# A change to a kernel

A Trainium2 kernel in raw Bass. Each change is traced through the code before it is run; then its result is given, and at the end why.

## The inputs

From the reference program:

~~~python
D_MODEL = 1024
BATCH = 1
SEQ = 256
DEPTH = 1
D_MIX = D_MODEL
D_CONV = D_MIX // 2
CONV_GROUPS = 8
D_GLA = D_MIX - D_CONV
GLA_HEADS = 4
HEAD_V = D_GLA // GLA_HEADS
HEAD_K = HEAD_V // 2
D_GLA_K = GLA_HEADS * HEAD_K
GATE_RANK = 16
GATE_NORMALIZER = 16.0
CHUNK = 64
D_FF = 2816
CONV_WIDTH = 3
EPS = 1e-6
SPLIT_SIZES = (D_CONV, D_CONV, D_CONV,
               D_GLA_K, D_GLA_K, D_GLA, D_GLA,
               GATE_RANK, GATE_RANK)
D_IN = sum(SPLIT_SIZES)
QBLK = 128
P_DIM = 256
MLA_HEADS = 8
Q_LORA = 256
KV_LORA = 128
NOPE_D = 64
ROPE_D = 32
V_D = 64
ROPE_THETA = 10000.0
ML_HEADS = 4
ML_HD = 128
ML_W = ML_HEADS * ML_HD
CONV_K = 4
MIX_W = MLA_HEADS * V_D + ML_W
IN_W = Q_LORA + KV_LORA + ROPE_D + ML_W + ML_W + ML_HEADS + ML_HEADS
N_GROUPS = 4
EXPERTS_PER_GROUP = 8
N_EXPERTS = N_GROUPS * EXPERTS_PER_GROUP
TOP_K = 2
D_EXPERT = 256
MOE_BLK = 128
_drawn_inputs = setup_inputs
def setup_inputs(seed=0):
    out = dict(first_inputs(seed))
    for name, value in second_inputs(seed + 1).items():
        if name != "x":
            out[name + "_2"] = value
    return out
def setup_inputs(seed=0):
    import zlib
    import numpy as np
    out = dict(_drawn_inputs(seed))
    spreads = {}
    factors = {'gate_bias_fwd': 2.871,
     'gate_bias_bwd': 2.804,
     'q_norm_g_2': 8.0,
     'kv_norm_g_2': 7.984,
     'conv_b_2': 3.882,
     'b_igate_2': 64.0,
     'mh_norm_g_2': 13.791,
     'ml_skip_2': 24.863,
     'b_router_group_2': 64.0,
     'b_router_expert_2': 42.057,
     'norm_ple_g_2': 64.0,
     'norm_ffn_g_2': 6.189}
    for name, (base, spread) in spreads.items():
        noise = np.random.default_rng([zlib.crc32(name.encode()), seed]).standard_normal(out[name].shape)
        drawn = base * np.exp(spread * noise) if base else spread * noise
        out[name] = jnp.asarray(drawn.astype(out[name].dtype))
    for name, factor in factors.items():
        out[name] = (out[name] * factor).astype(out[name].dtype)
    return out
~~~

## The kernel

This version passes the check below. Parts that the changes do not touch are left out, as marked.

~~~python
from contextlib import ExitStack
import numpy as np
import concourse.bass as bass
from concourse import mybir
F32 = mybir.dt.float32
F32R = mybir.dt.float32r
BF16 = mybir.dt.bfloat16
I32 = mybir.dt.int32
ALU = mybir.AluOpType
ACT = mybir.ActivationFunctionType
AX = mybir.AxisListType.X
P = 128
SEQ = 256
TB = SEQ // P
D = 1024
KD = D // P
# ... lines 17 to 19 left out
CH = 64
# ... lines 21 to 50 left out
def build(nc, a, out):
    with ExitStack() as ctx:
        sems = {}
        STEPS = {
# ... lines 55 to 61 stand in the diff
                         ("pw_done", 4), ("half_back", 1)),
            "act_mix1": (("lr_ready", 1), ("q_ready", 1), ("ln_ready", 1), ("k_ready", 1), ("v_ready", 2),
# ... lines 64 to 68 left out
                         ("floor_ready", 1), ("raw_ready", 3), ("wexp_ready", 1), ("raw_late", 3), ("wexp_late", 3),
                         ("mv_ready", 2), ("e_ready", 6), ("pT_ready", 1), ("ple_turned", 2)),
# ... lines 71 to 84 stand in the diff
                          ("pw_ready", 4)),
        }
        shared = {}
        for group, steps in STEPS.items():
            base = 0
            for step, count in steps:
                shared[step] = (group, base)
                base += count
        def at(name, n):
            return n + shared[name][1] if name in shared else n
        def sig(name):
            name = shared[name][0] if name in shared else name
            if name not in sems:
                sems[name] = ctx.enter_context(nc.semaphore(name))
            return sems[name]
        def sb(name, shape, dt=F32):
            return ctx.enter_context(nc.sbuf_tensor(name, shape, dt))
        ps = ctx.enter_context(nc.psum_tensor("ps", [P, 8, 512], F32))
        x_tok = sb("x_tok", [P, TB, D])
        hh_at = -(-nc.sbuf_base // 32) * 32
        hh = sb("hh", [P, 2 * TB * D])
        hn = hh[:, 0:TB * D].rearrange("p (b d) -> p b d", b=TB)
        hT = hh[:, TB * D:2 * TB * D].rearrange("p (k t) -> p k t", k=KD)
# ... lines 108 to 124 left out
        stat = sb("stat", [P, 64])
        small = sb("small", [P, 48])
        cw = sb("cw", [P, 132])[:]
        arena_at = -(-nc.sbuf_base // 32) * 32
        NAR = 19072 - (arena_at // 4 + 19072) % 8
        arena = sb("arena", [P, NAR])
# ... lines 131 to 133 left out
        def rounded(name, base, word, n):
            return nc.alloc_sbuf_tensor_at(name, [P, n], F32R, offset=base + 4 * word).ap()
# ... lines 136 to 140 left out
        off = [0]
        def take(n):
            o = off[0]
            off[0] += n
            assert off[0] <= NAR, off
            return arena[:, o:o + n]
        def v3(t, a_):
            return t.rearrange("p (a b) -> p a b", a=a_)
# ... lines 149 to 182 left out
        h1 = [v3(rounded("h1_high", junk_at, 0, 2 * D), KD), v3(rounded("h1_low", hh_at, 0, 2 * D), KD)]
        y1 = [v3(rounded("y1_high", arena_at, NAR - UNIT, 2 * D), KD), v3(rounded("y1_low", hh_at, 2 * D, 2 * D), KD)]
        off[0] = 0
        iot0 = take(SEQ + CAP + 1)
        iot = iot0[:, 1:]
        ustrict = take(P)
# ... lines 189 to 192 left out
        quarter = v3(take(32), 2)
        pos = take(2)
        off[0] += -off[0] % 8
# ... lines 196 to 204 stand in the diff
        PTOK = off[0] - 512
        frow3 = tmpP.rearrange("p a b c -> p (a b c)")[0:44, 0:3 * P].rearrange("r (t c) -> r t c", t=3)
        FRONT = NAR - 4 * UNIT
        assert off[0] <= FRONT
        off[0] = FRONT
# ... lines 210 to 213 left out
        KEEP = off[0]
        assert (arena_at // 4 + KEEP) % 8 == 0
        w_up_parts = rounded("w_up_parts", arena_at, KEEP, 8192).rearrange("p (c part k n) -> p c part k n", c=4, part=2, k=KD)
        w_up_hl = [w_up_parts[:, :, part] for part in range(2)]
        uact_hl = [v4(t, 2, 2) for t in split_pair("uact", arena_at, KEEP + 8192, 1024)]
        hT_hl = [v3(t, KD) for t in split_pair("hT", W_at, 0, 2048)]
# ... lines 220 to 222 left out
        off[0] = KEEP
        csq = take(256)
        nmax, rsum = (v3(take(16), TB) for _ in range(2))
        off[0] += 16
        off[0] += 208
# ... lines 228 to 237 left out
        kTa = v3(take(2048), A_HEADS)
        assert off[0] <= KEEP + UNIT
# ... lines 240 to 246 stand in the diff
        off[0] = KEEP + 2 * UNIT
        szT = v3(take(1024), 4)
# ... lines 249 to 251 left out
        assert off[0] <= NAR
        off[0] = FRONT
        qTa = v3(take(2048), A_HEADS)
        v2 = v4(take(TB * A_HEADS * (VD + 1)), TB, A_HEADS)
        gat = v3(take(3 * 256), 3)
        assert off[0] <= KEEP
# ... lines 258 to 262 left out
        SA = ((0, 0, 4, 4), (1, 0, 2, 6), (1, 2, 2, 7), (0, 4, 4, 5), (1, 4, 2, 0), (1, 6, 2, 1))
        ST = ((0, 0, 2), (0, 2, 2), (1, 0, 4), (0, 4, 2), (0, 6, 2), (1, 4, 4))
        ST_BANK = (3, 7, 0, 1, 3, 7)
        PV = ((0, 0, 4), (0, 1, 5), (1, 0, 6), (1, 1, 7))
# ... lines 267 to 285 left out
        off[0] = ROUTE
# ... lines 287 to 339 left out
        def par_c(name, i, n=1):
            c = col[name] + i
            return par[:, c:c + n]
# ... lines 343 to 384 left out
        OUT_PARTS = ((0, 0, 512, 5), (1, 0, 512, 7), (0, 512, 1024, 4), (1, 512, 768, 6), (1, 768, 1024, 0))
# ... lines 386 to 405 left out
        KV_AT = (((5, 0), (1, 0), (5, 256)), ((0, 0), (6, 0), (0, 256)))
# ... lines 407 to 410 left out
        def _(sp):
# ... lines 412 to 523 left out
            for b, half, name, count in ((0, 1, "out_half", 1), (0, 0, "out_half", 2), (1, 0, "out_ready", 1), (1, 1, "out_half", 3)):
                sp.wait_ge(sig(name), count)
                o = slice(512 * half, 512 * half + 512)
                sp.dma_start(out[0, b * P:(b + 1) * P, o], hn[:, b, o]).then_inc(sig("stored"), 16)
            sp.wait_ge(sig("stored"), 64)
        @block.gpsimd
        def _(pool):
# ... lines 531 to 539 left out
            pool.affine_select(out=ident[:], in_=ident[:], compare_op=ALU.not_equal, fill=1.0, base=0,
                               pattern=[[-1, P]], channel_multiplier=1).then_inc(sig("ident_ready"), 1)
            pool.memset(rmask.rearrange("p (c t) -> p c t", t=CH)[:, :, 0:1], 0.0).then_inc(sig("rmask_ready"), 1)
            pool.affine_select(out=mask2[:, 0, :], in_=mask2[:, 0, :], compare_op=ALU.is_ge, fill=0.0, base=0,
                               pattern=[[1, P]], channel_multiplier=-1).then_inc(sig("mask_cut"), 1)
            pool.affine_select(out=mask2[:, 1, :], in_=mask2[:, 1, :], compare_op=ALU.is_ge, fill=0.0, base=0,
                               pattern=[[-1, P]], channel_multiplier=1).then_inc(sig("mask_cut"), 1)
            pool.wait_ge(sig("mask_cut"), 2)
            pool.affine_select(out=mask2[:, :, 0:CH], in_=mask2[:, :, 0:CH], compare_op=ALU.is_ge, fill=0.0,
                               base=CH - 1, pattern=[[0, 2], [0, CH]], channel_multiplier=-1).then_inc(sig("mask_cut"), 1)
            pool.affine_select(out=mask2[:, :, CH:P], in_=mask2[:, :, CH:P], compare_op=ALU.is_ge, fill=0.0,
                               base=-CH, pattern=[[0, 2], [0, CH]], channel_multiplier=1).then_inc(sig("mask_cut"), 1)
            pool.wait_ge(sig("dense_high"), 1)
            pool.tensor_tensor(piece(panel_hl(0)[1], 0, 0), piece(panel(0), 0, 0),
                               piece(panel_hl(0)[0], 0, 0).bitcast(F32), ALU.subtract).then_inc(sig("q_low"), 1)
# ... lines 555 to 561 stand in the diff
            for i in range(ROPE // 2):
                inv = float(np.float32(1.0) / np.float32(np.float32(THETA) ** (np.float32(2 * i) / np.float32(ROPE))))
                pool.memset(invf[:, i:i + 1], inv).then_inc(sig("cleared2"), 1)
                n += 1
                pool.wait_ge(sig("cleared2"), n)
# ... lines 567 to 585 stand in the diff
            pool.memset(mrow[0:1, P:3 * P], NEG).then_inc(sig("mask_built"), 1)
            pool.wait_ge(sig("down_high"), 2 * (NPAIR - 1) + 1)
            pool.tensor_tensor(last_dn[1][0], DN[0][:, 0], last_dn[0][0].bitcast(F32), ALU.subtract).then_inc(sig("last_low"), 1)
            pool.wait_ge(sig("last_low"), at("last_low", 1))
            pool.wait_ge(sig("mlp_done"), 1)
            pool.memset(xmT[:, :, 0:3], 0.0).then_inc(sig("edges_ready"), 1)
# ... lines 592 to 598 stand in the diff
                o = (slice(None), slice(2 * q, 2 * q + 2))
                pool.wait_ge(sig("dense_high"), 32 + 8 + n + 1)
                pool.tensor_tensor(wo_low[h][o], PAN[4 + h][o], wo_part(h, q).bitcast(F32), ALU.subtract).then_inc(sig("dense_rest"), 1)
# ... lines 602 to 610 left out
            pool.tensor_tensor(xcT[:], xcT[:], par_c("ml_skip_2", 0, 4).unsqueeze(2).broadcast_to([P, 4, SEQ]), ALU.mult)                .then_inc(sig("gates_folded"), 1)
            pool.tensor_tensor(szT[:], szT[:], par_c("mh_norm_g_2", 0, 4).unsqueeze(2).broadcast_to([P, 4, SEQ]), ALU.mult)                .then_inc(sig("gates_folded"), 1)
# ... lines 613 to 622 left out
            for b in range(TB):
                pool.wait_ge(sig("std_ready"), 2 * 4 + b + 1)
                pool.tensor_scalar(stat[:, 16 + b:17 + b], stat[:, 16 + b:17 + b], EPS, None, ALU.add).then_inc(sig("step_clear"), 1)
                pool.wait_ge(sig("step_clear"), 4 + b)
                pool.tensor_tensor(stat[:, 18 + b:19 + b], stat[:, 16 + b:17 + b], minus_half, ALU.pow).then_inc(sig("rple_ready"), 1)
            for b in range(TB):
                pool.wait_ge(sig("sum_ready"), b + 1)
                pool.tensor_tensor(stat[:, 22 + b:23 + b], small[:, 38 + b:39 + b], minus_half, ALU.pow).then_inc(sig("ms_ready"), 1)
        @block.scalar
        def _(act):
# ... lines 633 to 650 left out
            def hand_over(r, b):
                n = 2 * r + b
                for h in range(2):
# ... lines 654 to 657 left out
                    act.activation(junk[:, 512 * h:512 * h + 512], ps[:, 4 + 2 * b + h, :], ACT.Square, scale=D ** -0.5,
                                   accum_out=stat[:, 60 + h:61 + h]).then_inc(sig("ysq_ready"), 1)
                if n == 3:
                    act.wait_ge(sig("am_done"), at("am_done", 1))
# ... lines 662 to 664 left out
                act.activation(stat[:, 42 + 4 * r + b:43 + 4 * r + b], stat[:, 40 + 4 * r + b:41 + 4 * r + b], ACT.Sqrt,
                               bias=stat[:, 61:62]).then_inc(sig("ystd_ready"), 1)
                c = 4 * (r + 1) + b
                for h in range(2):
                    act.wait_ge(sig("xh_ready"), 2 * n + h + 1)
                    act.activation(junk[:, 512 * h:512 * h + 512], x_tok[:, b, 512 * h:512 * h + 512], ACT.Square, scale=D ** -0.5,
                                   accum_out=stat[:, 62 + h:63 + h]).then_inc(sig("xhsq_ready"), 1)
                act.wait_ge(sig("xms_ready"), n + 1)
                act.wait_ge(sig("xhsq_ready"), 2 * n + 2)
                act.activation(stat[:, c + 2:c + 3], stat[:, c:c + 1], ACT.Sqrt, bias=stat[:, 63:64]).then_inc(sig("std_ready"), 1)
                act.wait_ge(sig("rstd_ready"), n + 1)
                act.mul(hn[:, b, 512:D], x_tok[:, b, 512:D], stat[:, c + 2:c + 3]).then_inc(sig("hn_half"), 1)
            def round_h(j):
                b, h = divmod(j, 2)
                act.wait_ge(sig("hT_ready"), 4 + j + 1)
                o = (slice(None), slice(4 * h, 4 * h + 4), slice(b * P, b * P + P))
                act.copy(hT_hl[0][o], hT[o]).then_inc(sig("hT_high"), 1)
# ... lines 682 to 911 left out
            def exp_scores(n):
                b, h, heads, bank = SA[n]
# ... lines 914 to 988 left out
            def last_weight():
                act.wait_ge(sig("moe_done"), 2)
                act.dma_start(gbc[:], a["final_norm_g_2"].rearrange("(a n) -> a n", a=1).broadcast_to([P, D])).then_inc(sig("gbc_landed"), 16)
# ... lines 992 to 999 left out
            def turned_ple(j):
                b, h = divmod(j, 2)
                act.wait_ge(sig("hT_done"), 4 * 4 + TURN_ORDER.index(j) + 1)
# ... lines 1003 to 1006 left out
            def round_hp(j):
                b, h = divmod(j, 2)
                o = (slice(None), slice(4 * h, 4 * h + 4), slice(b * P, b * P + P))
                if j % 2:
                    act.wait_ge(sig("hT_ready"), 4 * 4 - 1 + TURN_ORDER.index(j) + 1)
                else:
                    act.wait_ge(sig("ple_turned"), at("ple_turned", j // 2 + 1))
                act.copy(hpT[0][o], hT[o]).then_inc(sig("y1_high"), 1)
            def gated(n):
                b, lo, hi, bank = OUT_PARTS[n]
                act.wait_ge(sig("rple_ready"), b + 1)
                act.wait_ge(sig("pg_done"), n + 1)
                act.activation(sgate[:, b, lo:hi], ps[:, bank, 0:hi - lo], ACT.Sigmoid, scale=stat[:, 18 + b:19 + b]).then_inc(sig("sgate_ready"), 1)
# ... lines 1020 to 1025 left out
            def squares_ple(b):
# ... lines 1027 to 1029 left out
                act.activation((junk[:], hn[:, 0, :])[b], x_tok[:, b, :], ACT.Square, scale=D ** -0.5,
                               accum_out=stat[:, 16 + b:17 + b]).then_inc(sig("std_ready"), 1)
            def scaled(b, half):
# ... lines 1033 to 1035 left out
                act.activation(hn[o], hn[o], ACT.Copy, scale=stat[:, 22 + b:23 + b]).then_inc(sig("out_half"), 1)
# ... lines 1037 to 1039 left out
            act.copy(x_tok[:, 1, 0:512], ps[:, 6, :]).then_inc(sig("xs_ready"), 1)
# ... lines 1041 to 1068 left out
        def _(dve):
# ... lines 1070 to 1073 left out
            def normed(b):
                std = stat[:, 2 + b:3 + b]
                dve.wait_ge(sig("std_ready"), b + 1)
                link(dve.reciprocal(std, std))
                dve.tensor_scalar(hn[:, b, :], x_tok[:, b, :], std, None, ALU.mult).then_inc(sig("hn_ready"), 1)
# ... lines 1079 to 1082 left out
            for j in range(4):
                b, h = divmod(j, 2)
                dve.wait_ge(sig("hT_done"), j + 1)
                dve.tensor_tensor(hT[:, 4 * h:4 * h + 4, b * P:(b + 1) * P], ps[:, j, :].rearrange("p (k t) -> p k t", k=4),
                                  par_c("norm_mix_pre", 4 * h, 4).unsqueeze(2).broadcast_to([P, 4, P]),
# ... lines 1088 to 1094 stand in the diff
            def hand_over(r, gain):
                dve.wait_ge(sig("gbc_landed"), 16 * (r + 1))
                for b in range(TB):
                    n = 2 * r + b
                    dve.wait_ge(sig("y_done"), n + 1)
                    for h in (1, 0):
                        if h == 0:
                            dve.wait_ge(sig("ysq_ready"), 2 * n + 1)
                            dve.tensor_scalar(stat[:, 40 + 4 * r + b:41 + 4 * r + b], stat[:, 60:61], EPS, None,
                                              ALU.add).then_inc(sig("yms_ready"), 1)
# ... lines 1105 to 1111 stand in the diff
                    link(dve.reciprocal(ry, ry))
                    dve.wait_ge(sig("yg_ready"), 2 * n + 2)
                    for h in range(2):
                        o = (slice(None), b, slice(512 * h, 512 * h + 512))
                        dve.scalar_tensor_tensor(x_tok[o], hn[o], ry, x_tok[o], ALU.mult, ALU.add).then_inc(sig("xh_ready"), 1)
# ... lines 1117 to 1119 left out
                    dve.wait_ge(sig("xhsq_ready"), 2 * n + 1)
                    dve.tensor_scalar(stat[:, c:c + 1], stat[:, 62:63], EPS, None, ALU.add).then_inc(sig("xms_ready"), 1)
# ... lines 1122 to 1129 stand in the diff
                        for j in (2 * b, 2 * b + 1):
                            lower_h(j)
                if r == 1:
                    turn_out(r + 1, gain, 2)
                    turn_out(r + 1, gain, 3)
            def lower_h(j):
# ... lines 1136 to 1138 left out
                dve.tensor_tensor(hT_hl[1][o], hT[o], hT_hl[0][o].bitcast(F32), ALU.subtract).then_inc(sig("hT_low"), 1)
            for j in range(4):
# ... lines 1141 to 1143 left out
                dve.tensor_tensor(h1[1][o], hT[o], h1[0][o].bitcast(F32), ALU.subtract).then_inc(sig("h1_low"), 1)
            def remainder(n, chunks=range(4)):
                for c in chunks:
                    dve.wait_ge(sig("dense_high"), 4 * n + c + 1)
                    dve.tensor_tensor(piece(panel_hl(n)[1], n, c), piece(panel(n), n, c),
                                      piece(panel_hl(n)[0], n, c).bitcast(F32), ALU.subtract).then_inc(sig("dense_low"), 1)
# ... lines 1150 to 1159 left out
            for d, name in enumerate(("gate_bias_fwd", "gate_bias_bwd")):
                dve.wait_ge(sig("pre_done"), at("pre_done", d + 1))
                dve.tensor_tensor(v3(zz[:, d, :], 2), v3(ps[:, 4 + d, :], 2),
                                  par_c(name, 0, 2).unsqueeze(2).broadcast_to([P, 2, SEQ]), ALU.add).then_inc(sig("z_ready"), 1)
# ... lines 1164 to 1173 left out
            dve.tensor_tensor(v3(tmp[:, 0, :], 8), totf[:, 0:8].unsqueeze(2).broadcast_to([P, 8, CH]),
                              v3(cum[:, 0, :], 8), ALU.subtract).then_inc(sig("rest_half"), 1)
            link(dve.tensor_tensor(tmp[:, 1, :], cum[:, 1, :], la[:, 1, :], ALU.subtract))
            dve.tensor_tensor(v3(cum[:, 1, :], 8), totf[:, 8:16].unsqueeze(2).broadcast_to([P, 8, CH]),
                              v3(tmp[:, 1, :], 8), ALU.subtract).then_inc(sig("cum_ready"), 1)
# ... lines 1179 to 1205 left out
            for k in range(3):
                dve.wait_ge(sig("kv_done"), at("kv_done", 3))
                for d in range(2):
                    bank, o = KV_AT[d][k]
# ... lines 1210 to 1253 left out
            for b in range(TB):
                o = (slice(None), slice(4, 8), slice(b * P, b * P + P))
                dve.wait_ge(sig("y1_high"), b + 2)
                dve.tensor_tensor(y1[1][o], yT[o], y1[0][o].bitcast(F32), ALU.subtract).then_inc(sig("y1_low"), 1)
            remainder(7, (2, 3))
            def split_up(p, q, chunks=range(4)):
                for c in chunks:
                    i, g = divmod(c, 2)
                    dve.wait_ge(sig("up_high"), p * 4 + c + 1)
                    dve.tensor_tensor(w_up_hl[1][:, c], U[q][:, :, g, i * P:(i + 1) * P],
                                      w_up_hl[0][:, c].bitcast(F32), ALU.subtract).then_inc(sig("up_low"), 1)
            split_up(0, 0)
            hand_over(0, "norm_ffn_pre")
            def conv_mlp(p, q, h, more=True):
# ... lines 1268 to 1285 left out
                def lower_down(i):
                    dve.wait_ge(sig("down_high"), p * 2 + i + 1)
                    dve.tensor_tensor(w_dn_hl[1][:, i], DN[q][:, i], w_dn_hl[0][:, i].bitcast(F32),
                                      ALU.subtract).then_inc(sig("down_low"), 1)
# ... lines 1290 to 1313 left out
            for i in range(2):
# ... lines 1315 to 1327 left out
                if i == 0:
                    dve.wait_ge(sig("down_high"), p * 2 + 2)
                    dve.tensor_tensor(last_dn[1][1], DN[0][:, 1], last_dn[0][1].bitcast(F32), ALU.subtract).then_inc(sig("down_low"), 1)
                dve.wait_ge(sig("uact_ready"), p + 2 + i)
                dve.wait_ge(sig("uact_high"), p + 1 + i)
                dve.tensor_tensor(uact_hl[1][:, 0, i], uact[0][:, i], uact_hl[0][:, 0, i].bitcast(F32), ALU.subtract)\
                   .then_inc(sig("uact_low"), 1)
            hand_over(1, "norm_mix_g_2")
            for j in range(4):
# ... lines 1337 to 1339 left out
                dve.tensor_tensor(h1[1][o], hT[o], h1[0][o].bitcast(F32), ALU.subtract).then_inc(sig("hT_low"), 1)
            def lower_xm(c):
                o = (slice(None), slice(None), slice(c * P, c * P + P))
                dve.wait_ge(sig("dense_high"), 32 + c + 1)
# ... lines 1344 to 1350 stand in the diff
            MAGIC = 12582912.0
            LIM = 3.1415925
            each = quarter.unsqueeze(1).broadcast_to([P, TB, 2, ROPE // 2])
            link(dve.tensor_copy(ptk, pos.bitcast(I32)))
            link(dve.tensor_tensor(ang, ptk.unsqueeze(2).unsqueeze(3).broadcast_to([P, TB, 2, ROPE // 2]),
                                   invf.unsqueeze(1).unsqueeze(1).broadcast_to([P, TB, 2, ROPE // 2]), ALU.mult))
            link(dve.scalar_tensor_tensor(turns, ang, float(1 / TWO_PI), each, ALU.mult, ALU.add))
            link(dve.tensor_scalar(turns, turns, MAGIC, MAGIC, ALU.add, ALU.subtract))
# ... lines 1359 to 1361 left out
            link(dve.tensor_scalar(arg, arg, LIM, -LIM, ALU.min, ALU.max))
            dve.sem_inc(sig("ang_ready"), 1)
            lower_xm(1)
            for b in range(TB):
                dve.wait_ge(sig("c_done"), at("c_done", b + 1))
                dve.tensor_tensor(ift[:, b, :], ps[:, 2 + b, QL + KVL + ROPE:QL + KVL + ROPE + 8], bif,
                                  ALU.add).then_inc(sig("gz_ready"), 1)
            lower_xm(2)
            lower_xm(3)
            dve.wait_ge(sig("cstd_ready"), at("cstd_ready", 1))
            link(dve.reciprocal(stat[:, 48:52], stat[:, 48:52]))
            for b in range(TB):
                for n, o in ((QL, 0), (KVL, QL)):
                    c = 48 + 2 * b + (o > 0)
                    dve.tensor_scalar(cn[:, b, o:o + n], ps[:, 2 + b, o:o + n], stat[:, c:c + 1], None,
                                      ALU.mult).then_inc(sig("cn_ready"), 1)
# ... lines 1378 to 1380 left out
            sin, cos = (sc[:, :, n:n + 1, :].broadcast_to([P] + half) for n in range(2))
# ... lines 1382 to 1384 left out
            for n, op in ((0, ALU.subtract), (1, ALU.add)):
                dve.tensor_tensor(krt.rearrange("p b (d n c) -> p b d n c", d=2, n=2)[:, :, :, n, :],
                                  kro[0][:, :, n:n + 1, :].broadcast_to([P] + half),
                                  kro[1][:, :, n:n + 1, :].broadcast_to([P] + half), op).then_inc(sig("gk_ready"), 1)
            tq = trig.rearrange("p b (d n c) -> p b d n c", d=2, n=2)
            dve.tensor_scalar(tq[:, :, 0], cos, A_SCALE, None, ALU.mult).then_inc(sig("gk_ready"), 1)
# ... lines 1391 to 1394 left out
            ins.then_inc(sig("gk_ready"), 1)
            dve.wait_ge(sig("gln_ready"), at("gln_ready", 1))
            dve.scalar_tensor_tensor(ift[:, :, 4:8], ift[:, :, 4:8], 0.0, flog, ALU.min, ALU.subtract).then_inc(sig("flog_ready"), 1)
            def lower_z(c):
                o = (slice(None), slice(None), slice(c * P, c * P + P))
                dve.wait_ge(sig("dense_high"), 32 + 4 + c + 1)
                dve.tensor_tensor(z_low[o], PAN[1][o], proj_high[:, c].bitcast(F32), ALU.subtract).then_inc(sig("dense_rest"), 1)
            lower_z(0)
            lower_z(1)
            gi, gz, gb = (gat[0:4, n, :] for n in range(3))
            for b in range(TB):
                dve.wait_ge(sig("cT_done"), at("cT_done", b + 1))
                dve.tensor_tensor(cT[:, :, b * P:(b + 1) * P], v3(ps[:, b, 0:384], 3),
                                  par_c("q_norm_g_2", 0, 3).unsqueeze(2).broadcast_to([P, 3, P]), ALU.mult)\
                   .then_inc(sig("cT_ready"), 1)
# ... lines 1410 to 1412 left out
            link(dve.tensor_tensor_scan(gb, onesr[0:4], gz, 0.0, ALU.mult, ALU.add))
# ... lines 1414 to 1419 stand in the diff
                raw, high, low = latent_piece(j)
                dve.wait_ge(sig("lat_high"), at("lat_high", j + 1))
                dve.tensor_tensor(low, raw, high.bitcast(F32), ALU.subtract).then_inc(sig("lat_low"), 1)
            def conv2(h, tap_done, done):
                dve.wait_ge(sig(tap_done), at(tap_done, h % 2 + 1))
                for tap in range(1, 4):
                    ins = dve.scalar_tensor_tensor(xcT[:, h, :], xmT[:, h, tap:tap + 256], par_c("conv_w_2", 4 * tap + h), xcT[:, h, :],
# ... lines 1427 to 1436 left out
            dve.wait_ge(sig("edges_ready"), 1)
# ... lines 1438 to 1441 left out
            dve.tensor_copy(ufl, ps[:, 6, 8:16]).then_inc(sig("ucol_ready"), 1)
# ... lines 1443 to 1477 left out
            def divide(h):
# ... lines 1479 to 1487 left out
                dve.tensor_tensor(hmt.rearrange("p b (h e) -> p b h e", h=4)[:, :, h, :], nd[:, :, 0:128],
                                  den.unsqueeze(2).broadcast_to([P, 2, P]), ALU.mult).then_inc(sig("hm_ready"), 1)
# ... lines 1490 to 1494 left out
            def attended(n):
                b, hq, bank = PV[n]
# ... lines 1497 to 1500 left out
                dve.tensor_tensor(v3(otok[:, b, 256 * hq:256 * hq + 256], 4), o[:, :, 0:VD],
                                  r.unsqueeze(2).broadcast_to([P, 4, VD]), ALU.mult).then_inc(sig("o_ready"), 1)
            def lower_out(n, k, b, src):
                o = (slice(None), slice(k, k + 4), slice(b * P, b * P + P))
                dve.wait_ge(sig("y1_high"), 3 + n + 1)
                dve.tensor_tensor(h1[1][o], src, h1[0][o].bitcast(F32), ALU.subtract).then_inc(sig("y1_low"), 1)
# ... lines 1507 to 1622 left out
            def lower_slots(half, n):
                bank, name = ((3, "ypa_ready"), (2, "ypb_ready"))[half]
# ... lines 1625 to 1686 left out
            def lower_hp(j):
# ... lines 1688 to 1690 left out
                dve.tensor_tensor(hpT[1][o], hT[o], hpT[0][o].bitcast(F32), ALU.subtract).then_inc(sig("y1_low"), 1)
            def lower_gate(n):
# ... lines 1693 to 1695 left out
                dve.tensor_tensor(wpg_low[h][o], wpg[h][o], wpg_high[h][o].bitcast(F32), ALU.subtract).then_inc(sig("dense_rest"), 1)
            def turned_ple(j):
                b, h = divmod(j, 2)
                dve.wait_ge(sig("hT_done"), 4 * 4 + TURN_ORDER.index(j) + 1)
                dve.tensor_tensor(hT[:, 4 * h:4 * h + 4, b * P:(b + 1) * P], v3(ps[:, TURN_BANK[j], :], 4),
                                  par_c("norm_ple_g_2", 4 * h, 4).unsqueeze(2).broadcast_to([P, 4, P]),
                                  ALU.mult).then_inc(sig("hT_ready"), 1)
            dve.wait_ge(sig("half_back"), at("half_back", rounds))
            for b in range(TB):
                dve.tensor_copy(x_tok[:, b, 512:D], ps[:, 5 + 2 * b, :]).then_inc(sig("x_ready"), 1)
# ... lines 1706 to 1709 left out
            dve.tensor_copy(x_tok[:, 0, 0:512], ps[:, 4, :]).then_inc(sig("x_ready"), 1)
# ... lines 1711 to 1724 left out
            def finished(n):
# ... lines 1726 to 1729 left out
                dve.tensor_tensor(x_tok[o], x_tok[o], sgate[o], ALU.add).then_inc(sig("xo_ready"), 1)
            def weighted(n):
# ... lines 1732 to 1734 left out
                dve.tensor_tensor(hn[o], x_tok[o], gbc[:, lo:hi], ALU.mult).then_inc(sig("weight_ready"), 1)
# ... lines 1736 to 1750 left out
            dve.tensor_scalar(hn[:, 1, 0:512], hn[:, 1, 0:512], stat[:, 23:24], None, ALU.mult).then_inc(sig("out_ready"), 1)
        @block.tensor
        def _(pe):
            def keep_busy(bank, n):
                for _ in range(n):
                    pe.matmul(ps[:, bank, :], zb[:, 0:P], zb[:], start=True, stop=True, skip_group_check=True)
            pe.wait_ge(sig("cleared"), 5)
            keep_busy(4, 6)
            pe.wait_ge(sig("ident_ready"), 1)
            pe.wait_ge(sig("rows_landed"), 16)
            pe.transpose(ps[:, 7, 0:NROW], prow[0:NROW, :], ident[0:NROW, 0:NROW]).then_inc(sig("par_done"), 1)
            keep_busy(4, 6)
# ... lines 1763 to 1774 stand in the diff
                pe.matmul(o, lhs[0], rhs[0], start=first, stop=False, skip_group_check=True)
                pe.matmul(o, lhs[0], rhs[1], start=False, stop=False, skip_group_check=True)
                return pe.matmul(o, lhs[1], rhs[0], start=False, stop=last_k, skip_group_check=True)
            def project_T(n, tile, bank, signal):
                for i in range(2):
                    pe.wait_ge(sig("dense_low"), 4 * n + tile + i + 1)
                    o = slice((tile + i) * P, (tile + i + 1) * P)
                    for k in range(KD):
                        w = [t[:, tile + i, k, :] if n == 0 else t[:, k, o] for t in panel_hl(n)]
                        last = product(ps[:, bank, 256 * i:256 * i + 256], w,
                                       [t[:, k, :] for t in h1], k == 0, k == KD - 1)
                last.then_inc(sig(signal), 1)
            for j in range(4):
                b, h = divmod(j, 2)
                pe.wait_ge(sig("hn_ready"), b + 1)
                for k in range(4):
                    last = pe.transpose(ps[:, j, k * P:(k + 1) * P], hn[:, b, (4 * h + k) * P:(4 * h + k + 1) * P], ident[:])
                last.then_inc(sig("hT_done"), 1)
# ... lines 1793 to 1798 left out
            for b in range(TB):
                for k in range(KD):
                    if k % 4 == 0:
                        pe.wait_ge(sig("hT_ready"), 2 * b + k // 4 + 1)
# ... lines 1803 to 1850 left out
            for k in range(3):
                for d in range(2):
                    c = (k, 3 - k)[d]
                    b, r = c // 2, 64 * (c % 2)
                    bank, o = KV_AT[d][k]
# ... lines 1856 to 1991 left out
            def down_last(b, i):
                pe.wait_ge(sig("uact_low"), NPAIR + i)
                if i == 0:
                    pe.wait_ge(sig("last_low"), at("last_low", 1))
# ... lines 1996 to 2013 left out
            last.then_inc(sig("am_done"), 1)
            pe.wait_ge(sig("y_done"), 4)
# ... lines 2016 to 2033 stand in the diff
            def tiles(low, banks, ready, base, signals, behind, between):
                for h in range(2):
                    for i in range(2):
                        c = 2 * h + i
                        pe.wait_ge(sig(ready), base + c + 1)
# ... lines 2039 to 2045 left out
            tiles(xm_low, (6, 7), "dense_low", 32, ("xm_done", "xm_done"), 0, compressed_done)
            pe.wait_ge(sig("cn_ready"), at("cn_ready", 4))
            for b in range(TB):
                for k in range(3):
                    last = pe.transpose(ps[:, b, k * P:(k + 1) * P], cn[:, b, k * P:(k + 1) * P], ident[:])
                last.then_inc(sig("cT_done"), 1)
            pe.wait_ge(sig("gk_ready"), at("gk_ready", 4))
# ... lines 2053 to 2058 left out
                    last = pe.transpose(ps[0:4, 5, 256 * n + b * P:256 * n + (b + 1) * P], ift[:, b, 4 * n:4 * n + 4], ident[:])
            last.then_inc(sig("turned_done"), 1)
# ... lines 2061 to 2068 stand in the diff
                pe.wait_ge(sig("gates_ready"), at("gates_ready", 1))
                pe.wait_ge(sig("xm_ready"), at("xm_ready", 2))
                for n, row in ((0, 0), (1, 2)):
                    for b in range(TB):
                        o = 8 * n + 4 * b
                        last = pe.transpose(ps[:, 6, o:o + 4], gat[0:4, row, b * P:(b + 1) * P], ident[0:4, 0:4])
                last.then_inc(sig("gT_done"), 1)
                spread_max(0)
            tiles(z_low, (2, 3), "dense_rest", 0, ("z2_done", "z2_late"), 2, turn_gates)
# ... lines 2078 to 2080 left out
            pe.wait_ge(sig("ct_low"), at("ct_low", 1))
            for hp in range(4):
                if hp % 2 == 0:
                    pe.wait_ge(sig("lat_low"), at("lat_low", hp // 2 + 1))
# ... lines 2085 to 2092 left out
            pe.wait_ge(sig("lat_low"), at("lat_low", 3))
            for i in range(2):
                pe.wait_ge(sig(("ucol_ready", "gi_ready")[i]), at(("ucol_ready", "gi_ready")[i], 1))
# ... lines 2096 to 2117 left out
            def scores(n):
                b, h, heads, bank = SA[n]
# ... lines 2120 to 2169 left out
            def attend(n):
                b, hq, bank = PV[n]
# ... lines 2172 to 2343 left out
            def down_half(n, g, j, fs=range(2)):
                half, bank = ((1, 2), (0, 3))[j]
# ... lines 2346 to 2489 left out
~~~

## The check

Each version is built for the chip and then run in the instruction-level simulator with its race detector on. The run must end, and the outputs must be finite and agree with the reference within bounds. A version can fail by a data race, a semaphore race, a deadlock, NaN or inf, wrong values, a read of memory that it has not written, or a refusal by the build. The simulator fills memory that was never written with NaN and refuses most reads of bytes that still belong to an earlier tile. The race detector takes semaphore waits and drains, with what follows from them, as order. Queue order serves between TensorE's matmuls and transposes, except in the row-tile case below; on another engine it does not order a compute instruction's write after an earlier compute instruction's read, whatever the distance. It also counts as data races, when nothing orders them, two engines on one PSUM bank and 32-partition quadrant, reads included; two matmuls from different row tiles of one tiling mode into one bank and quadrant; and two Pool instructions in which different Q7 cores both read or both write the same 16 partitions, the cores being counted from each operand's start partition. A wait on an engine's compute instruction covers its earlier compute instructions. Most reads of SBUF or PSUM bytes last written under another tensor's name are refused, padding included.

## Change 1, to the kernel above

~~~diff
--- before.py
+++ after.py
@@ -55,7 +55,7 @@
             "pe_mix1": (("par_done", 1), ("turned_par", 1), ("lr_done", 1), ("q_done", 1), ("pre_done", 2), ("k_done", 1), ("v_done", 2), ("gc_done", 2),
                         ("scores_done", 4), ("kot_done", 2), ("gv_done", 2), ("kv_done", 3), ("gb_done", 2),
                         ("o_done", 2), ("go_done", 2), ("onT_done", 2), ("u_done", 3), ("u_turned", 1)),
-            "pe_mix2": (("am_done", 1), ("c_done", 2), ("xm_done", 2), ("cT_done", 2), ("turned_done", 1), ("z2_done", 1),
+            "pe_mix2": (("am_done", 1), ("turn_first", 2), ("c_done", 2), ("xm_done", 2), ("cT_done", 2), ("turned_done", 1), ("z2_done", 1),
                         ("gT_done", 1), ("negM_done", 1), ("z2_late", 1), ("negM_late", 1), ("qa_done", 4), ("ka_done", 2), ("v2_done", 2),
                         ("mq_done", 2), ("sa_done", 3), ("sa_late", 3), ("mv_done", 2)),
             "pe_route": (("oT_done", 2), ("hmT_done", 2), ("pT_done", 1), ("y2_done", 1), ("y2_half", 1), ("y2_late", 1), ("logits_done", 2), ("rank_done", 1),
@@ -71,14 +71,14 @@
             "dve_mix1": (("params_out", 3), ("z_ready", 2), ("rest_half", 1), ("cum_ready", 1), ("qk_ready", 6), ("PT_ready", 4),
                          ("m_ready", 2), ("conv_a", 9), ("ya_ready", 1), ("oms_ready", 1), ("on_ready", 2),
                          ("yb_ready", 2)),
-            "dve_mix2": (("gz_ready", 2), ("cn_ready", 4), ("gk_ready", 4), ("cT_ready", 2),
-                         ("gates_ready", 1), ("ct_low", 1), ("lat_low", 3), ("conv2_done", 2), ("ucol_ready", 1),
+            "dve_mix2": (("hn_first", 1), ("hT_first", 2), ("gz_ready", 2), ("cn_ready", 4), ("gk_ready", 4), ("cT_ready", 2),
+                         ("gates_ready", 1), ("split_high", 1), ("split_low", 1), ("ct_low", 1), ("lat_low", 3), ("conv2_done", 2), ("ucol_ready", 1),
                          ("conv2_late", 2), ("qr_ready", 2), ("qr_late", 2),
                          ("max_ready", 6)),
             "landed_root": (("q0_landed", 16), ("uq_landed", 32)),
             "landed_root2": (("q1_landed", 16), ("wqk_landed", 16), ("wm_landed", 16)),
             "pool_root": (("q_low", 1),),
-            "pool_low": (("const2", 5), ("last_low", 1)),
+            "pool_low": (("const2", 9), ("last_low", 1)),
             "landed_late": (("xm_landed", 16), ("last_landed", 16)),
             "landed_later": (("zw_landed", 16), ("gate_landed", 16)),
             "dve_route": (("hmn_ready", 8), ("ym_ready", 2), ("sel_ready", 2), ("msub_ready", 1), ("first_count", 1), ("gsub_ready", 1),
@@ -196,9 +196,11 @@
         cwp = [take(12) for _ in range(2)]
         bns = v3(take(48), 8)
         ROUTE = off[0]
-        sel4 = v3(take(512), 4)
+        sel4 = v3(rounded("sel4", arena_at, off[0], 512), 4)
+        off[0] += 512
         cmask = take(256)
         onesr = take(256)
+        picked = v3(arena[:, ROUTE + 512:ROUTE + 1024], 4)
         off[0] += 144
         counts = take(P).bitcast(BF16)
         ptok = v3(take(512), 2)
@@ -240,7 +242,10 @@
         off[0] = KEEP + UNIT
         cT = v3(take(768), 3)
         xmT = v3(take(4 * 259), 4)
-        off[0] += 512
+        off[0] += 4
+        assert (arena_at // 4 + off[0]) % 8 == 0
+        maxima = rounded("maxima", arena_at, off[0], 256)
+        off[0] += 508
         am = v3(take(512), M_HEADS)
         vext = take(2 * 4 * 129).rearrange("p (b h e) -> p b h e", b=2, h=4)
         assert off[0] <= KEEP + 2 * UNIT
@@ -555,7 +560,7 @@
             pool.wait_ge(sig("q_low"), 1)
             pool.wait_ge(sig("x_ready"), 2)
             n = 0
-            for t, v in ((sel4, 0.0), (cmask, 0.0), (ustrict, 1.0), (onesr[0:4], 1.0), (quarter[:, 0, :], 0.0), (quarter[:, 1, :], 0.25)):
+            for t, v in ((sel4.bitcast(F32), 0.0), (picked, 0.0), (ustrict, 1.0), (quarter[:, 0, :], 0.0), (quarter[:, 1, :], 0.25)):
                 pool.memset(t, v).then_inc(sig("cleared2"), 1)
                 n += 1
                 pool.wait_ge(sig("cleared2"), n)
@@ -567,19 +572,26 @@
             pool.iota(iot0, pattern=[[1, SEQ + CAP + 1]], base=0, channel_multiplier=0,
                       allow_small_or_imprecise_dtypes=True).then_inc(sig("cleared2"), 1)
             pool.wait_ge(sig("cleared2"), n + 1)
-            pool.affine_select(out=sel4[0:4], in_=sel4[0:4], compare_op=ALU.not_equal, fill=-1.0, base=0,
+            pool.affine_select(out=picked[0:4], in_=picked[0:4], compare_op=ALU.not_equal, fill=-1.0, base=0,
                                pattern=[[-1, 4], [0, P]], channel_multiplier=1).then_inc(sig("const2"), 1)
             pool.wait_ge(sig("const2"), 1)
+            pool.tensor_copy(sel4[0:4], picked[0:4]).then_inc(sig("const2"), 1)
+            pool.tensor_copy(sel4[32:36], picked[0:4]).then_inc(sig("const2"), 1)
+            pool.wait_ge(sig("const2"), 3)
+            pool.memset(cmask, 0.0).then_inc(sig("const2"), 1)
+            pool.wait_ge(sig("const2"), 4)
+            pool.memset(onesr[0:4], 1.0).then_inc(sig("const2"), 1)
+            pool.wait_ge(sig("const2"), 5)
             pool.affine_select(out=cmask[:, 0:P], in_=cmask[:, 0:P], compare_op=ALU.is_ge, fill=NEG, base=0,
                                pattern=[[1, P]], channel_multiplier=-1).then_inc(sig("const2"), 1)
-            pool.wait_ge(sig("const2"), 2)
+            pool.wait_ge(sig("const2"), 6)
             pool.affine_select(out=ustrict, in_=ustrict, compare_op=ALU.is_gt, fill=0.0, base=0,
                                pattern=[[1, P]], channel_multiplier=-1).then_inc(sig("const2"), 1)
-            pool.wait_ge(sig("const2"), 3)
+            pool.wait_ge(sig("const2"), 7)
             pool.tensor_copy(counts[:, 0:P], ustrict).then_inc(sig("const2"), 1)
-            pool.wait_ge(sig("const2"), 4)
+            pool.wait_ge(sig("const2"), 8)
             pool.memset(counts[:, P:2 * P], 1.0).then_inc(sig("const2"), 1)
-            pool.wait_ge(sig("const2"), 5)
+            pool.wait_ge(sig("const2"), 9)
             pool.wait_ge(sig("up_low"), (NPAIR - 1) * 4)
             pool.memset(mrow[0:1, 0:CH], 1.0).then_inc(sig("mask_built"), 1)
             pool.memset(mrow[0:1, CH:P], 0.0).then_inc(sig("mask_built"), 1)
@@ -592,7 +604,8 @@
             pool.wait_ge(sig("edges_ready"), 1)
             pool.memset(vext[:, :, :, 128:129], 1.0).then_inc(sig("edges_ready"), 1)
             pool.memset(v2[:, :, :, VD:VD + 1], 1.0).then_inc(sig("edges_ready"), 1)
-            pool.wait_ge(sig("edges_ready"), 3)
+            pool.memset(maxima.bitcast(F32), 0.0).then_inc(sig("edges_ready"), 1)
+            pool.wait_ge(sig("edges_ready"), 4)
             pool.wait_ge(sig("conv2_late"), at("conv2_late", 2))
             def lower_wo(n):
                 h, q = WO_PARTS[n]
@@ -1088,7 +1101,15 @@
                                   ALU.mult).then_inc(sig("hT_ready"), 1)
             def turn_out(r, gain, j):
                 b, h = divmod(j, 2)
-                bank = (j, j + 2 * b)[r == 2]
+                bank = (j, (0, 1 + 4 * b)[h])[r == 2]
+                if r == 2 and h == 0:
+                    dve.wait_ge(sig("turn_first"), at("turn_first", b + 1))
+                    dve.tensor_tensor(hT[:, 0:2, b * P:(b + 1) * P], v3(ps[:, bank, 0:256], 2),
+                                      par_c(gain, 0, 2).unsqueeze(2).broadcast_to([P, 2, P]), ALU.mult).then_inc(sig("hT_first"), 1)
+                    dve.wait_ge(sig("hT_done"), 4 * r + j + 1)
+                    dve.tensor_tensor(hT[:, 2:4, b * P:(b + 1) * P], v3(ps[:, 4, 256:512], 2),
+                                      par_c(gain, 2, 2).unsqueeze(2).broadcast_to([P, 2, P]), ALU.mult).then_inc(sig("hT_ready"), 1)
+                    return
                 dve.wait_ge(sig("hT_done"), 4 * r + j + 1)
                 dve.tensor_tensor(hT[:, 4 * h:4 * h + 4, b * P:(b + 1) * P], v3(ps[:, bank, :], 4),
                                   par_c(gain, 4 * h, 4).unsqueeze(2).broadcast_to([P, 4, P]), ALU.mult).then_inc(sig("hT_ready"), 1)
@@ -1105,7 +1126,6 @@
                         dve.tensor_tensor(hn[:, b, 512 * h:512 * h + 512], ps[:, 4 + 2 * b + h, :], gbc[:, 512 * h:512 * h + 512],
                                           ALU.mult).then_inc(sig("yg_ready"), 1)
                         if h == 1 and b == 1 and r == 1:
-                            turn_out(r + 1, gain, 0)
                             turn_out(r + 1, gain, 1)
                     ry = stat[:, 42 + 4 * r + b:43 + 4 * r + b]
                     dve.wait_ge(sig("ystd_ready"), n + 1)
@@ -1122,8 +1142,15 @@
                     dve.wait_ge(sig("std_ready"), 2 * (r + 1) + b + 1)
                     dve.reciprocal(stat[:, c + 2:c + 3], stat[:, c + 2:c + 3]).then_inc(sig("rstd_ready"), 1)
                     dve.wait_ge(sig("rstd_ready"), n + 1)
-                    dve.tensor_scalar(hn[:, b, 0:512], x_tok[:, b, 0:512], stat[:, c + 2:c + 3], None,
-                                      ALU.mult).then_inc(sig("hn_ready"), 1)
+                    if n == 2:
+                        dve.tensor_scalar(hn[:, 0, 0:256], x_tok[:, 0, 0:256], stat[:, c + 2:c + 3], None,
+                                          ALU.mult).then_inc(sig("hn_first"), 1)
+                        dve.tensor_scalar(hn[:, 0, 256:512], x_tok[:, 0, 256:512], stat[:, c + 2:c + 3], None,
+                                          ALU.mult).then_inc(sig("hn_ready"), 1)
+                        turn_out(r + 1, gain, 0)
+                    else:
+                        dve.tensor_scalar(hn[:, b, 0:512], x_tok[:, b, 0:512], stat[:, c + 2:c + 3], None,
+                                          ALU.mult).then_inc(sig("hn_ready"), 1)
                     if r == 0:
                         for j in (2 * b, 2 * b + 1):
                             turn_out(r + 1, gain, j)
@@ -1344,7 +1371,7 @@
                 dve.tensor_tensor(xm_low[o], PAN[0][o], proj_high[:, c].bitcast(F32), ALU.subtract).then_inc(sig("dense_low"), 1)
             lower_xm(0)
             dve.wait_ge(sig("small_landed"), 16 * 8)
-            dve.wait_ge(sig("const2"), 3)
+            dve.wait_ge(sig("const2"), 7)
             TWO_PI = 2 * np.pi
             HI = 6.28125
             LO = float(TWO_PI - HI)
@@ -1414,6 +1441,10 @@
             link(dve.tensor_tensor(gi, gi, gb, ALU.subtract))
             link(dve.tensor_tensor_scan(gz, onesr[0:4], gi, 0.0, ALU.mult, ALU.max))
             dve.tensor_tensor(gb, gb, gz, ALU.add).then_inc(sig("gates_ready"), 1)
+            dve.wait_ge(sig("edges_ready"), 4)
+            dve.tensor_copy(maxima[0:4], gz).then_inc(sig("split_high"), 1)
+            dve.wait_ge(sig("split_high"), at("split_high", 1))
+            dve.tensor_tensor(maxima[32:36], gz, maxima[0:4].bitcast(F32), ALU.subtract).then_inc(sig("split_low"), 1)
             dve.wait_ge(sig("ct_high"), at("ct_high", 1))
             dve.tensor_tensor(cT_hl[1], cT, cT_hl[0].bitcast(F32), ALU.subtract).then_inc(sig("ct_low"), 1)
             for j in range(3):
@@ -1763,12 +1794,18 @@
             def turn_h(r, b, halves=range(2)):
                 for h in halves:
                     j = 2 * b + h
-                    bank = (j, j + 2 * b)[r == 2]
-                    if h == 0:
+                    bank = (j, (0, 1 + 4 * b)[h])[r == 2]
+                    if h == 1:
+                        pe.wait_ge(sig("hn_half"), 2 * (r - 1) + b + 1)
+                    elif r == 2 and b == 0:
+                        pe.wait_ge(sig("hn_first"), at("hn_first", 1))
+                    else:
                         pe.wait_ge(sig("hn_ready"), 2 * r + b + 1)
-                    else:
-                        pe.wait_ge(sig("hn_half"), 2 * (r - 1) + b + 1)
                     for k in range(4):
+                        if r == 2 and h == 0 and k == 2:
+                            last.then_inc(sig("turn_first"), 1)
+                            pe.wait_ge(sig("hn_ready"), 2 * r + b + 1)
+                            bank = 4
                         last = pe.transpose(ps[:, bank, k * P:(k + 1) * P], hn[:, b, (4 * h + k) * P:(4 * h + k + 1) * P], ident[:])
                     last.then_inc(sig("hT_done"), 1)
             def product(o, lhs, rhs, first, last_k):
@@ -2016,18 +2053,19 @@
             pe.sem_inc(sig("mlp_done"), 2)
             pe.wait_ge(sig("a2_landed"), 16)
             turn_h(2, 0)
-            keep_busy(2, 1)
             for b in range(TB):
                 for k in range(KD):
-                    if k % 4 == 0:
+                    if k == 0:
+                        pe.wait_ge(sig("hT_first"), at("hT_first", b + 1))
+                    elif k % 2 == 0 and k < 6:
                         pe.wait_ge(sig("hT_ready"), 4 * 2 + 2 * b + k // 4 + 1)
                     if b == 1 and k == 0:
                         pe.wait_ge(sig("am_ready"), at("am_ready", 1))
                     last = pe.matmul(ps[:, 2 + b, 0:424], hT[:, k, b * P:(b + 1) * P], wA[:, k, :],
                                      start=(k == 0), stop=(k == KD - 1))
-                    if b == 0 and k >= 6:
-                        turn_h(2, 1, (k - 6,))
                 last.then_inc(sig("c_done"), 1)
+                if b == 0:
+                    turn_h(2, 1)
             def compressed_done():
                 pe.wait_ge(sig("c_done"), at("c_done", 2))
                 pe.sem_inc(sig("a2_used"), 1)
@@ -2061,8 +2099,9 @@
             def spread_max(n):
                 if n == 1:
                     pe.wait_ge(sig("krope_spread"), at("krope_spread", 2))
+                pe.wait_ge(sig("split_low"), at("split_low", 1))
                 for i in range(2):
-                    last = pe.matmul(ps[:, (7, 4)[n], 256 * i:256 * i + 256], sel4[0:4, 2 * n + i, :], gat[0:4, 1, :],
+                    last = pe.matmul(ps[:, (7, 4)[n], 256 * i:256 * i + 256], sel4[0:36, 2 * n + i, :], maxima[0:36, :],
                                      start=True, stop=True)
                 last.then_inc(sig(("negM_done", "negM_late")[n]), 1)
             def turn_gates():
~~~

### Trace

1. The hunks, in the diff's order.
- STEPS `pe_mix2`: `("turn_first", 2)` goes between `am_done` and `c_done`.
- STEPS `dve_mix2`: `hn_first` 1, `hT_first` 2, `split_high` 1 and `split_low` 1 are added. `const2` becomes 9 in `pool_low`.
- Memory: `sel4` becomes an F32R tensor at the same arena offset. `picked` aliases the words of `cmask` and `onesr`. `maxima` (256 words, F32R) sits in a former 512-word gap.
- Pool: memsets and copies of `sel4`, `picked`, `cmask` and `onesr`; `const2` runs to 9; `maxima` is cleared, with `edges_ready` to 4.
- DVE `turn_out`: for r == 2 and h == 0, it reads bank 0 columns 0:256, then bank 4 columns 256:512. The call for j = 0 moves after the b = 0 normalisation, which is split in halves.
- DVE: the `const2` wait goes from 3 to 7; `gz` is split into `maxima[0:4]` and `maxima[32:36]`.
- PE `turn_h`: banks, waits and `turn_first`. The compressed projection loop: new waits, and `turn_h(2, 1)` moves behind `c_done`. `spread_max` contracts 36 rows.

2. Pool constants. The list now holds five memsets and `n` counts them. `const2` goes 1 (`picked` select), 2 and 3 (`sel4` copies), 4 (`cmask`), 5 (`onesr`), 6 (`cmask` select), 7 (`ustrict` select), 8 and 9 (`counts`). `picked` spans ROUTE+512 to ROUTE+1024, exactly `cmask` plus `onesr`. Is it overwritten while a copy still reads it? `pool.wait_ge(sig("const2"), 3)` stands before the `cmask` memset. Both copies read `picked[0:4]` from start partition 0, so the same core reads. DVE waits for 7, which covers `onesr` at 5 and `ustrict` at 7. `last_low` has base 9 and is read through `at`. This closes.

3. `maxima` and `sel4` bytes. The words before `maxima` are 768 + 1036 + 4 = 1808, a multiple of 8, and 4 + 508 = 512 keeps the following offsets. Are rows 4 to 31 unwritten in the 36-row matmul? `pool.memset(maxima.bitcast(F32), 0.0)` and `(sel4.bitcast(F32), 0.0)` write all 128 rows under the right names. DVE waits `edges_ready` 4 before its copies, and PE waits `split_low`, which DVE reaches after that wait. The subtraction's inputs `gz` and `maxima[0:4]` both start at partition 0, so the warning in the Trainium skill's VectorE page about inputs in different quadrants does not apply. Output columns number 256, inside a bank. Closed.

4. `dve_mix2` order. Bases: `hn_first` 0, `hT_first` 1, `gz_ready` 3. DVE emits `hn_first` (value 1) at n == 2, then `hT_first` in `turn_out(.., 0)` (value 2), then `hT_first` in `turn_out(.., 2)` at the end of `hand_over(1)` (value 3), then `gz_ready`. `split_high` and `split_low` follow `gates_ready` and precede `ct_low`. The order agrees with the table.

5. `hT_done` and `hT_ready`. PE emits j = 0, 1, 2, 3, giving 9 to 12. DVE calls j = 0 (after the n == 2 halves), j = 1 (within b = 1, h = 1), then 2 and 3. PE waits 9 at k = 2 and 10 at k = 4 for b = 0, then 11 and 12 for b = 1. Is there a cycle? `turn_out(.., 0)` needs `turn_first` 1, which PE gives after `hn_first`, and then `hn_ready` 5, already emitted by DVE. `turn_out(.., 1)` needs the h = 1 transposes, which need ACT's `hn_half` 3, after `rstd_ready` of n = 2. PE passes `y_done` 4 before `turn_h(2, 0)`, so apart from `turn_out(.., 1)` DVE's b = 1 work does not need PE to go further. No cycle is seen.

6. `pe_mix2` order. Bases: `am_done` 0, `turn_first` 1, `c_done` 3. So `at("turn_first", 1)` is 2, `at("turn_first", 2)` is 3, `at("c_done", 1)` is 4 and `at("c_done", 2)` is 5. The table needs both `turn_first` increments before the first `c_done`. PE's program order:
- `last.then_inc(sig("am_done"), 1)`: the semaphore goes to 1.
- `turn_h(2, 0)`, h = 0, k = 2: `last.then_inc(sig("turn_first"), 1)` takes it to 2.
- Projection, b = 0: `last.then_inc(sig("c_done"), 1)` stands at the level of `for k`, inside `for b`, so it fires here: 3.
- `if b == 0: turn_h(2, 1)`: `turn_first` again: 4.
- Projection, b = 1: `c_done`: 5.
Thus value 3 is reached by the b = 0 projection, before the b = 1 transposes. The removed code issued the h = 0 part of `turn_h` at k = 6, ahead of `c_done`; the new placement puts it behind.

7. What does the early value release? In `turn_out(2, gain, 2)`, b = 1: `dve.wait_ge(sig("turn_first"), at("turn_first", b + 1))` waits for 3. It is met by `c_done` of b = 0. DVE then reads `v3(ps[:, bank, 0:256], 2)`, bank 0. PE writes that region in `turn_h(2, 1)` after `hn_ready` 6.
Does another edge order the two? DVE increments `hn_ready` to 6 in its n == 3 work, before `turn_out(.., 2)`; that gives PE the go-ahead and orders nothing back. The next DVE wait on PE, `hT_done` 11, stands after the bank 0 read. ACT's part in the n == 3 hand-over does not depend on the b = 1 transposes. So the read and the transposes into bank 0 are unordered, on all 128 partitions. The Trainium skill's PSUM page says a TensorE write and a VectorE read on one bank and quadrant must be guarded; the only guard here has already been met.

8. Could it be a semaphore race instead? All increments of `pe_mix2` shown come from PE in program order; the wait for 3 has a definite increment, merely the wrong one. Waits for `c_done` 1 (value 4) come after `turn_first` 2, so they cover the projection. This does not turn into a hang, since the total is still 5 and DVE reaches its `c_done` waits only after giving `hn_ready` 6.

9. Remaining bank uses. Bank 4 columns 256:512 are written after `hn_ready` 5, by which time DVE and ACT are done with the b = 0 halves in banks 4 and 5. The second use of bank 0 waits `hn_ready` 6, which lies behind DVE's first `turn_out` read. Bank 5 for j = 3 follows likewise. These close, and only the read in step 7 is open.

10. Forecast. The address, initialisation and counting checks on the `maxima` path close. The fault is in the shared `pe_mix2` numbering: `c_done` of b = 0 takes the value meant for the second `turn_first`, so DVE's bank 0 read for b = 1 is not ordered after PE's transposes into it. The missing order exists on every schedule, so the detector should report a data race on PSUM bank 0 before stale values reach the outputs.

Verdict before the run: it fails with a data race (chance of passing: 4 in 100).

### Result

The version failed with a data race.

~~~text
PsumBankConflict: PSUM bank conflict (core 0): DVE READ(ps) and the earlier PE WRITE(ps) both use PSUM bank 0, partitions 0-31, and nothing orders them: the earlier instruction is PE instruction #2110 and engine DVE is only synchronized with PE instructions through #2108.
Prior Instruction I-5247 :  PE Matmult out=[dt.float32@ps_set+128:[[4096, 128], [1, 128]]] in=[dt.float32@ident_set:[[128, 128], [1, 128]], dt.float32@hh_set+1152:[[4096, 128], [1, 128]]] start_tensor_calc=True stop_tensor_calc=True is_transpose=True tile_size=(128, 128) tile_position=(0, 0)  update:S[pe_mix2]++1
Current Instruction I-2262 : DVE TensorTensor wait:S[pe_mix2]>=3 out=[dt.float32@hh_set+2176:[[4096, 128], [256, 2], [1, 128]]] in=[dt.float32@ps_set:[[4096, 128], [1, 256]], dt.float32@par_set+33:[[128, 128], [1, 2], [0, 128]]] op=AluOpType.mult  update:S[dve_mix2]++1
~~~

## Trying a fix

Steps 6 and 7 found it. PE #2110 is the second b = 1 transpose, carrying `turn_first`; DVE I-2262 waits for `pe_mix2` >= 3 and is covered only through #2108, likely the `c_done` matmul of b = 0. `turn_first` needs a PE count without `c_done` in between; finished `pe_mix1` gives one, keeping placement.

~~~diff
--- before.py
+++ after.py
@@ -55,6 +55,6 @@
             "pe_mix1": (("par_done", 1), ("turned_par", 1), ("lr_done", 1), ("q_done", 1), ("pre_done", 2), ("k_done", 1), ("v_done", 2), ("gc_done", 2),
                         ("scores_done", 4), ("kot_done", 2), ("gv_done", 2), ("kv_done", 3), ("gb_done", 2),
-                        ("o_done", 2), ("go_done", 2), ("onT_done", 2), ("u_done", 3), ("u_turned", 1)),
-            "pe_mix2": (("am_done", 1), ("turn_first", 2), ("c_done", 2), ("xm_done", 2), ("cT_done", 2), ("turned_done", 1), ("z2_done", 1),
+                        ("o_done", 2), ("go_done", 2), ("onT_done", 2), ("u_done", 3), ("u_turned", 1), ("turn_first", 2)),
+            "pe_mix2": (("am_done", 1), ("c_done", 2), ("xm_done", 2), ("cT_done", 2), ("turned_done", 1), ("z2_done", 1),
                         ("gT_done", 1), ("negM_done", 1), ("z2_late", 1), ("negM_late", 1), ("qa_done", 4), ("ka_done", 2), ("v2_done", 2),
                         ("mq_done", 2), ("sa_done", 3), ("sa_late", 3), ("mv_done", 2)),
~~~

The table puts 34 increments before `turn_first` in `pe_mix1`, so the waits become 35 and 36, each met only by its own transpose. `pe_mix2` returns to `am_done` 1 and `c_done` 2 and 3, matching PE order. No new semaphore is needed and no earlier `pe_mix1` base moves. The risk is a left-out `pe_mix1` increment that departs from the table, or a second fault in the `maxima` path or the moved bank uses. Chance of passing: 82 in 100.

The patched version passed the check.

The run confirms that the moved table entry orders DVE's bank 0 read and that the left-out `pe_mix1` counts agree with the table; the patched version was not run on a chip. It cures the fault and keeps the early half read and the moved `turn_h(2, 1)`. It gives up only having the entry in the table of its own phase. A wait for `hT_done` 11 before the read would also serve, but would lose the split for b = 1.

## Why change 1 failed

A wait for at least a count is met by whichever increment brings the semaphore there, and `at` only adds a base from the table; this follows from `base += count` in the kernel. Before the change, `hT_done`, which is not in the printed tables, guarded DVE's whole read of the bank.

A chip could be harmed too: the Trainium skill's PSUM page states that a TensorE write and a VectorE read of one bank and quadrant at the same time raise `PSUM_COLLISION`, with the reader mostly getting wrong data, and a read before the transposes takes stale values (not run).

The trace in hindsight. Step 6 decided it by listing PE's increments against the table, and step 7 named the pair of accesses that the message prints. Step 8's doubt about a semaphore race is settled, since a data race was reported. The patched version's pass bears out the forecast's view that the `maxima` path closes, and raised nothing on banks 4 and 5. Step 7's remark on ACT in the n == 3 hand-over, and step 9's on those banks, rest partly on left-out lines.

To carry over. Where several steps share one semaphore and a table gives each its base, list the increments in the engine's program order after an entry is added or a loop or call is moved, and check that every count falls where the table puts it.
